# A change to a kernel

A Trainium2 kernel in raw Bass. Each change is traced through the code before it is run; then its result is given, and at the end why.

## The inputs

From the reference program:

~~~python
D_MODEL = 1024
BATCH = 1
SEQ = 512
DEPTH = 2
CTX_LEN = 256
GRID_W = 64
N_EVEN = (DEPTH + 1) // 2
N_ODD = DEPTH // 2
EPS = 1e-6
D_FOURIER = D_MODEL // 2
N_FOURIER_GROUPS = 4
FOURIER_GROUP_DIM = D_FOURIER // N_FOURIER_GROUPS
D_HYENA = D_MODEL // 2
HYENA_EMB_DIM = 33
HYENA_BANDS = (HYENA_EMB_DIM - 1) // 2
HYENA_FILTER_WIDTH = 64
HYENA_TARGET = 1e-2
HYENA_FAST_DECAY_PCT = 0.3
HYENA_SLOW_DECAY_PCT = 1.5
HYENA_MIN_DECAY = math.log(HYENA_TARGET) / HYENA_FAST_DECAY_PCT
HYENA_MAX_DECAY = math.log(HYENA_TARGET) / HYENA_SLOW_DECAY_PCT
MLA_HEADS = 16
Q_LORA_RANK = 256
KV_LORA_RANK = 128
QK_NOPE_DIM = 64
QK_ROPE_DIM = 32
V_HEAD_DIM = 64
QK_HEAD_DIM = QK_NOPE_DIM + QK_ROPE_DIM
ROPE_THETA = 10000.0
Q_BLOCK = 128
D_FF = 2816
N_MEM = 256
DA_HEADS = 4
DA_HEAD_DIM = 64
DA_V_DIM = 2 * DA_HEAD_DIM
DA_WIDTH = DA_HEADS * DA_V_DIM
HG_HEADS = 4
HG_DK = 128
HG_DV = 128
HG_WIDTH = HG_HEADS * HG_DV
HG_CHUNK = 64
HG_MIN_FORGET = 1e-20
MX_HEADS = 4
CONV_W = 3
def setup_inputs(seed=0):
    out = dict(first_inputs(seed))
    for name, value in second_inputs(seed + 1).items():
        if name != "x":
            out[name + "_2"] = value
    return out
def setup_inputs(seed=0):
    import zlib
    import numpy as np
    out = dict(_drawn_inputs(seed))
    spreads = {}
    factors = {'ctx': 3.252,
     'norm1': 7.996,
     'norm2': 33.733,
     'b_mod': 3.244,
     'ffn_conv_b': 64.0,
     'hy_conv_b': 8.0,
     'hy_filt_b1': 8.0,
     'hy_filt_b2': 8.0,
     'hy_filt_b3': 8.0,
     'hy_freq': 8.0,
     'mla_q_a_norm': 63.108,
     'mla_kv_a_norm': 64.0,
     'mla_q_norm': 58.258,
     'mla_k_norm': 64.0,
     'da_lambda_2': 3.129,
     'da_norm_g_2': 33.149,
     'hg_lb_fwd_2': 8.0,
     'hg_lb_bwd_2': 8.0,
     'hg_norm_g_2': 29.293,
     'conv_b_2': 6.651,
     'mem_2': 4.727,
     'w_mem_kv_2': 4.661}
    for name, (base, spread) in spreads.items():
        noise = np.random.default_rng([zlib.crc32(name.encode()), seed]).standard_normal(out[name].shape)
        drawn = base * np.exp(spread * noise) if base else spread * noise
        out[name] = __import__('jax').numpy.asarray(drawn.astype(out[name].dtype))
    for name, factor in factors.items():
        out[name] = (out[name] * factor).astype(out[name].dtype)
    return out
~~~

## The kernel

This version passes the check below. Parts that the changes do not touch are left out, as marked.

~~~python
import math
from contextlib import ExitStack
from functools import partial
import numpy as np
import concourse.bass as bass
from concourse import mybir
ALU = mybir.AluOpType
ACT = mybir.ActivationFunctionType
AX = mybir.AxisListType.X
F32 = mybir.dt.float32
F32R = mybir.dt.float32r
I32 = mybir.dt.int32
U8 = mybir.dt.uint8
D = 1024
S = 512
# ... lines 16 to 19 left out
LN_EPS = 1e-5
# ... lines 21 to 44 left out
    def up(self, *key):
        self.n += 1
        if key:
            assert Steps.counted or key not in self.value, key
            self.value[key] = self.n
        return self.sem, 1
    def at(self, *key):
        if not Steps.counted:
            return self.sem, self.value.get(key, 0)
        return self.sem, self.value[key]
    def now(self):
        return self.sem, self.n
# ... lines 57 to 67 left out
class Banks:
# ... lines 69 to 74 left out
    def take(self, *key):
        b = next(x for x in self.turn if x not in self.kept)
        self.turn.remove(b)
        self.turn.append(b)
        self.former[key], self.holder[b] = self.holder[b], key
        self.place[key] = b
        return b
# ... lines 82 to 89 left out
    def emptied(self, key, steps, *name):
        up = steps.up(*name)
        self.empty[key] = (steps.sem, steps.n)
        return up
    def free(self, *key):
        before = self.former[key]
        if before is None:
            return None, 0
        return self.empty[before] if Steps.counted else (None, 0)
# ... lines 99 to 106 left out
    def wait_ge(self, sem, value):
        if value > self.met.get(id(sem), 0):
            self.met[id(sem)] = value
            self.e.wait_ge(sem, value)
# ... lines 111 to 120 left out
        self.reciprocal, self.memset, self.copy_predicated = e.reciprocal, e.memset, e.copy_predicated
# ... lines 122 to 130 left out
class Ring:
# ... lines 132 to 137 left out
    def raw(self, src, n, parts=128):
# ... lines 139 to 142 left out
    def ask(self, upto):
        while self.asked < min(upto, len(self.splits)):
            src, n = self.splits[self.asked]
# ... lines 146 to 152 left out
        at = self.beside.setdefault(self.n, [])
        if name not in at:
            at.append(name)
    def ap(self, r):
        src, parts, n = self.order[r]
# ... lines 158 to 161 left out
        up = steps.up(*name)
# ... lines 163 to 169 left out
        self.last, self.kt = units[-1][0], units[-1][2]
# ... lines 171 to 175 left out
        for src, n, k0, k1 in srcs:
# ... lines 177 to 180 left out
    def rows(self, src, n0, n1, kt, per=8, k0=0, kind="n"):
# ... lines 182 to 197 left out
def program(nc, dr, out):
    ctx = ExitStack()
    with ctx:
# ... lines 201 to 204 left out
        X = sb("X", [128, 8, S])
# ... lines 206 to 213 left out
        ident = sb("ident", [128, 128])
        ones = sb("ones", [128, 128])
        masks = sb("masks", [128, 5 * 128], U8)
        T = sb("T", [128, NT, 512])
# ... lines 218 to 221 left out
        AR = nc.alloc_sbuf_tensor_at("AR", [128, ARENA], F32, offset=base)
# ... lines 223 to 225 left out
        PS = [ctx.enter_context(nc.psum_tensor(f"ps{i}", [128, 512], F32)) for i in range(8)]
        bank = Banks()
# ... lines 228 to 232 left out
        split, mod, nm, lin, filt, four = (works[x] for x in ("split", "mod", "norm", "lin", "filt", "four"))
# ... lines 234 to 238 left out
        def ps(*key):
            return PS[bank.place[key]]
        def col(name, i, parts=128):
            return pv[0:parts, PCOLS[name] + i:PCOLS[name] + i + 1]
# ... lines 243 to 304 left out
        def rest_to(pool, upto):
            while ring.rest <= min(upto, len(ring.splits) - 1):
# ... lines 307 to 311 left out
                pool.tensor_tensor(WL[:, p % SPLITS, 0:n], ring.ap(r), WH[:, p % SPLITS, 0:n],
                                   ALU.subtract).then_inc(*ring.frees(r, split.g, "low", p))
        def pair_pe(pe, L, ins, pair):
# ... lines 315 to 320 left out
            for k in range(pair[0].kt):
                c = slice(k * 128, k * 128 + 128)
                for g, streams, bs, p in opened:
# ... lines 324 to 326 left out
                    for i, (get, N, ready) in enumerate(streams):
                        o = PS[bs[i]][:, 0:N]
                        xh, xl = get(k)
                        if k == 0:
                            pe.wait_ge(*bank.free(L.name, g.key, i))
                        for done in ready(k):
                            pe.wait_ge(*done)
# ... lines 334 to 338 left out
        def unit_pe(pe, L, g, unit, streams, bs, order=None):
# ... lines 340 to 343 left out
            for k in order:
                c = slice((k - k0) * 128, (k - k0) * 128 + 128)
                high, low = WH[:, p % SPLITS, c], WL[:, p % SPLITS, c]
                first, last = k0 == 0 and k == order[0], k1 == g.kt and k == order[-1]
                for i, (get, N, ready) in enumerate(streams):
                    o = PS[bs[i]][:, 0:N]
                    xh, xl = get(k)
                    if first:
                        pe.wait_ge(*bank.free(L.name, g.key, i))
                    for done in ready(k):
                        pe.wait_ge(*done)
# ... lines 355 to 373 left out
        def token_tiles_pe(pe, L, g, ready):
            bs = [bank.take(L.name, g.key, t) for t in range(4)]
            bank.kept.update(bs)
            for p, k0, k1 in g.units:
                assert ring.next() == p
                pe.wait_ge(*split.g.at("low", p))
                for k in range(k0, k1):
                    c = slice((k - k0) * 512, (k - k0) * 512 + 512)
                    high, low = WH[:, p % SPLITS, c], WL[:, p % SPLITS, c]
                    for done in ready(k):
                        pe.wait_ge(*done)
                    xh, xl = hx(k)
                    for t in range(4):
                        tt = slice(t * 128, t * 128 + 128)
                        if k == 0:
                            pe.wait_ge(*bank.free(L.name, g.key, t))
# ... lines 390 to 402 left out
        def rows_pe(pe, c):
            b = bank.take("mod", c)
            pe.wait_ge(*bank.free("mod", c))
# ... lines 406 to 433 left out
        def adaln_pe(pe, chunks):
            def turned(c):
                b = bank.take("mod_t", c)
                pe.wait_ge(*bank.free("mod_t", c))
# ... lines 438 to 460 left out
        def some_pe(pe, c0, n):
            b = bank.take("mod_n", c0)
            pe.wait_ge(*bank.free("mod_n", c0))
# ... lines 464 to 468 left out
        def some_a(act, c0, n, waits=()):
            for done in waits:
                act.wait_ge(*done)
# ... lines 472 to 482 left out
        def first_sums_a(act, name, src, N, r):
            for k in range(8):
                if k >= 4:
                    act.wait_ge(*nm.v.at("first", name, k - 4 if k > 4 else 1))
                act.activation(T[:, 2 + k % 4 if k else r, 0:N], src(k), ACT.Square).then_inc(*nm.a.up("square", name, k))
        def first_sums_v(dve, name, N, r):
            dve.wait_ge(*nm.a.at("square", name, 0))
            for k in range(1, 8):
                dve.wait_ge(*nm.a.at("square", name, k))
                dve.wait_ge(*nm.v.now())
                dve.tensor_tensor(T[:, r, 0:N], T[:, r, 0:N], T[:, 2 + k % 4, 0:N], ALU.add).then_inc(
                    *nm.v.up("first", name, k))
        def first_sums_pe(pe, name, N, r):
            b = bank.take("sum", name)
# ... lines 497 to 510 stand in the diff
                total_pe(pe, name, 6 + s, N, T[:, 4 + (7 * len(sums) + s) % 2, 0:N], nm.a.at("square", name, 7))
        def gather_g(pool, name, k, acc, src, N, done):
            pool.wait_ge(*done)
            if k == 0:
                pool.tensor_copy(T[:, acc, 0:N], src).then_inc(*nm.g.up("add", name, k))
# ... lines 516 to 521 stand in the diff
                              ALU.add).then_inc(*bank.emptied(("sum", name), nm.v, "ms", name))
        def root_a(act, name, N, r):
            act.wait_ge(*nm.v.at("ms", name))
            act.activation(T[:, r, 0:N], T[:, r, 0:N], ACT.Sqrt).then_inc(*nm.a.up("root", name))
        def inverse_v(dve, name, N, r):
            dve.wait_ge(*nm.a.at("root", name))
            dve.reciprocal(T[:, r, 0:N], T[:, r, 0:N]).then_inc(*nm.v.up("inverse", name))
        class Stream:
            def __init__(self, name, src, N, gain, bias, parts, r=0):
                self.name, self.src, self.N, self.gain, self.bias, self.parts, self.r = name, src, N, gain, bias, parts, r
        def mod_streams(name, i, part, gains):
            res = []
            for s in range(2):
                res.append(Stream(name + "xc"[s], lambda k, s=s: xs[s][:, k, :], (S, SC)[s],
# ... lines 536 to 540 left out
        def in_pool(sts, k, s, inplace):
            return not inplace and (s == 1 if len(sts) == 2 else k % 2 == 1)
        def part_d(sts, j, k, s, inplace):
            return sts[s].src(k) if inplace else T[:, 2 + j % 4, 0:sts[s].N]
        def parts_v(dve, name, sts, inplace=False):
            items = part_items(sts)
            nst = len(sts)
            def low(j):
                k, s = items[j]
                if in_pool(sts, k, s, inplace):
                    return
                hi, lo = sts[s].parts(k)
                dve.wait_ge(*nm.a.at("high", name, j))
# ... lines 554 to 569 stand in the diff
                low(j)
        def parts_a(act, name, sts, inplace=False):
            items = part_items(sts)
            for j, (k, s) in enumerate(items):
                q, d = sts[s], part_d(sts, j, k, s, inplace)
                act.wait_ge(*nm.v.at("scaled", name, j))
                if in_pool(sts, k, s, inplace):
# ... lines 577 to 581 left out
            if inplace:
                for j, (k, s) in enumerate(items):
                    q, d = sts[s], part_d(sts, j, k, s, inplace)
                    act.wait_ge(*nm.v.at("low", name, j))
                    act.activation(d, d, ACT.Identity, bias=q.bias(k)).then_inc(*nm.a.up("kept", name, k))
        def parts_g(pool, name, sts):
            for j, (k, s) in enumerate(part_items(sts)):
                if in_pool(sts, k, s, False):
                    hi, lo = sts[s].parts(k)
                    pool.wait_ge(*nm.a.at("high", name, j))
                    pool.tensor_tensor(lo, part_d(sts, j, k, s, False), hi,
                                       ALU.subtract).then_inc(*nm.g.up("low", name, j))
        def parts_done(name, sts, s, inplace=False):
            return lambda k: [(nm.g if in_pool(sts, k, s, inplace) else nm.v).at("low", name, k * len(sts) + s)]
        def roots_v(dve, sts):
            for q in sts:
                root_v(dve, q.name, q.N, D, q.r, EPS)
            for q in sts:
                inverse_v(dve, q.name, q.N, q.r)
# ... lines 601 to 604 left out
        def norm_a(act, name, sts, c0, n):
            for q in sts:
                root_a(act, q.name, q.N, q.r)
            some_a(act, c0, n, [nm.pe.at("total", q.name) for q in sts])
            parts_a(act, name, sts)
        def ln_sums_a(act, q, n, done):
            act.wait_ge(*done)
            if n >= 2:
                act.wait_ge(*nm.g.at("add", q.name + "2", n - 2))
            act.activation(T[:, 4 + n % 2, :], X[:, n, :], ACT.Square).then_inc(*nm.a.up("square", q.name, n))
        def ln_sums_g(pool, q, n, done):
# ... lines 616 to 641 stand in the diff
            for s in range(nst):
                d = xs[s][:, n, :]
                dve.wait_ge(*split.pe.at("used", g.last))
                dve.scalar_tensor_tensor(d, ps(L.name, g.key, s)[:, 0:(S, SC)[s]],
                                         mods[layer][:, part * 8 + n, s:s + 1], d, ALU.mult, ALU.add).then_inc(
                    *bank.emptied((L.name, g.key, s), lin.v, "res", L.name, g.key, s))
        def residual_a(act, L, g, n, sums):
            for s, name in enumerate(sums):
# ... lines 650 to 653 left out
                act.activation(T[:, 4 + j % 2, 0:(S, SC)[s]], xs[s][:, n, :],
                               ACT.Square).then_inc(*nm.a.up("square", name, n))
        def residual_g(pool, n, sums):
            for s, name in enumerate(sums):
                if n == 7:
                    break
                N = (S, SC)[s]
                gather_g(pool, name, n, 6 + s, T[:, 4 + (n * len(sums) + s) % 2, 0:N], N, nm.a.at("square", name, n))
# ... lines 662 to 674 left out
        def conv_a(act, steps, name, dst, src, w1, b):
            act.activation(dst, src, ACT.Identity, scale=w1, bias=b).then_inc(*steps.up("conv", *name))
# ... lines 677 to 683 left out
        def sine_v(dve, name, dst, src, k, quarter):
            dve.wait_ge(*filt.v.now())
            dve.tensor_scalar(k, src, 1.0 / TWO_PI, 0.25 * quarter, ALU.mult, ALU.add).then_inc(*filt.v.up())
# ... lines 687 to 689 left out
            dve.tensor_scalar(k, k, MAGIC, None, ALU.subtract).then_inc(*filt.v.up())
            dve.wait_ge(*filt.v.now())
            dve.scalar_tensor_tensor(dst, k, -C1, src, ALU.mult, ALU.add).then_inc(*filt.v.up())
# ... lines 693 to 701 left out
        def filter_pe(pe):
            pe.wait_ge(*lds["z"])
            pe.wait_ge(*lds["fw"])
            for li in range(3):
                kp, before = (33, zin) if li == 0 else (64, zt)
                for h, (c0, c1) in enumerate(HALF):
# ... lines 708 to 710 left out
                    pe.wait_ge(*bank.free("filt", li, h))
# ... lines 712 to 716 left out
        def filter_v(dve):
# ... lines 718 to 732 left out
            dve.tensor_tensor(ang, sm[:, 76:80].unsqueeze(2).to_broadcast([128, 4, 8]),
                              sm[:, 68:76].unsqueeze(1).to_broadcast([128, 4, 8]), ALU.mult).then_inc(*filt.v.up())
# ... lines 735 to 800 left out
        def turn_u_pe(pe, s):
# ... lines 802 to 804 left out
            for kt in range(LT):
                b = bank.take("ut", s, kt)
                pe.wait_ge(*bank.free("ut", s, kt))
# ... lines 808 to 819 left out
        def tile_pe(pe, tb, s, kt):
            L, LT = LEN[s]
            for gp in range(2):
                b = bank.take("fa", s, kt, gp)
                pe.wait_ge(*bank.free("fa", s, kt, gp))
# ... lines 825 to 831 left out
            for d in range(2):
                b = bank.take("h", s, kt, d)
                pe.wait_ge(*bank.free("h", s, kt, d))
# ... lines 835 to 840 left out
        def tile_v(dve, s, kt):
# ... lines 842 to 866 left out
            dve.tensor_tensor(hm[s][:, kt, :], T[:, h, :], T[:, h + 1, :], ALU.subtract).then_inc(*hy.v.up("hm", s, kt))
# ... lines 868 to 888 left out
        def four_b_pe(pe, s):
# ... lines 890 to 892 left out
            for kt in range(LT):
# ... lines 894 to 899 left out
                for g in range(4):
                    pe.wait_ge(*bank.free("fb", s, g))
# ... lines 902 to 918 left out
        def four_b_v(dve, s):
            L, LT = LEN[s]
            H = L // 2
            for g in range(4):
# ... lines 923 to 926 left out
                dve.tensor_tensor(y[:, H:L], even, odd_half(s, g), ALU.subtract).then_inc(
                    *bank.emptied(("fb", s, g), four.v, "y", n))
        def sizes_pe(pe):
            b = bank.take("sizes")
            pe.wait_ge(*bank.free("sizes"))
# ... lines 932 to 937 left out
        def sizes_v(dve):
            dve.wait_ge(*hy.pe.at("sizes"))
            dve.reciprocal(sm[:, 192:200], ps("sizes")[:, 0:8]).then_inc(*bank.emptied(("sizes",), hy.v, "rn"))
        def dft_pe(pe, i, which, r):
            s, f = ORDER[i]
            L, LT = LEN[s]
            for j in range(2):
                x = 2 * which + j
                src = ut[s] if which else (hp, hm)[j][s]
# ... lines 947 to 1053 left out
        def idft_a(act, s):
            L = LEN[s][0]
            act.wait_ge(*hy.v.at("rn"))
            for c in range(4):
                act.wait_ge(*hy.pe.at("idft", s, c))
                act.wait_ge(*hy.pe.at("dft", 1 + s, 3, 0))
                act.activation(last_tile(s, c).rearrange("p (t e) -> p e t", e=2),
                               ps("idft", s, c)[:, 0:L].rearrange("p (e t) -> p e t", e=2), ACT.Identity,
                               scale=rn[:, s, c:c + 1]).then_inc(*bank.emptied(("idft", s, c), hy.a, "last", s, c))
# ... lines 1063 to 1363 left out
        def low_rank_a(act):
            for g in L_a.groups:
                cast_to(act, g.last + 2)
                act.wait_ge(*split.pe.at("used", g.last))
                gain = col("mla_q_a_norm", g.key) if g.key < 2 else col("mla_kv_a_norm", 0)
# ... lines 1369 to 1496 left out
        def heads_a(act, n):
# ... lines 1498 to 1509 left out
            for t in range(6):
                act.wait_ge(*mla.pe.at("kv", n, t))
                kv = ps("kv", n, t)[:, :].rearrange("p (h c) -> p h c", h=4)
                act.activation(ktok[:, t, :].rearrange("p (h c) -> p h c", h=4)[:, :, 0:64], kv[:, :, 0:64], ACT.Identity,
                               scale=rkv[:, t:t + 1]).then_inc(*mla.a.up())
                act.activation(VT[n % 2][:, t, :].rearrange("p (h c) -> p h c", h=4), kv[:, :, 64:128], ACT.Identity,
                               scale=rkv[:, t:t + 1]).then_inc(*bank.emptied(("kv", n, t), mla.a, "kv", n, t))
# ... lines 1517 to 1528 left out
            pool.tensor_tensor(squares_of(x), batch(x), batch(x), ALU.mult).then_inc(*mla.g.up("square", n, x))
# ... lines 1530 to 1606 left out
        def lat_scores_pe(pe, i):
# ... lines 1608 to 1610 left out
            for j, (c0, c1) in enumerate(CUTS):
                b = bank.take("ls", i, j)
                pe.wait_ge(*bank.free("ls", i, j))
                pe.matmul(PS[b][:, 0:c1 - c0], QT[n % 2][0:96, h, t * 128:t * 128 + 128], KT[n % 2][0:96, h, c0:c1], True,
                          True).then_inc(*att.pe.up("scores", i, j))
        def lat_max_v(dve, i):
            s8 = sums(i)
            if i >= 4:
                dve.wait_ge(*att.g.at("scaled", i - 4))
# ... lines 1620 to 1626 left out
        def lat_exp_a(act, i):
# ... lines 1628 to 1631 left out
            for j, (c0, c1) in enumerate(CUTS):
                act.activation(Pb[i % 3][:, c0:c1], ps("ls", i, j)[:, 0:c1 - c0], ACT.Exp, bias=s8[:, 2:3],
                               scale=factor(rq, i), accum_out=s8[:, 3 + j:4 + j]).then_inc(
                    *bank.emptied(("ls", i, j), att.a, "exp", i, j))
        def lat_sum_v(dve, i):
# ... lines 1637 to 1640 left out
            dve.reciprocal(s8[:, 5:6], s8[:, 5:6]).then_inc(*att.v.up("sum", i))
        def lat_scale_g(pool, i):
            pool.wait_ge(*att.v.at("sum", i))
            pool.wait_ge(*att.a.at("exp", i, 1))
            pool.tensor_tensor(Pb[i % 3], Pb[i % 3], sums(i)[:, 5:6].to_broadcast([128, 768]), ALU.mult).then_inc(
                *att.g.up("scaled", i))
        def lat_turn_pe(pe, i):
            for x in range(2):
                b = bank.take("lt", i, x)
                pe.wait_ge(*bank.free("lt", i, x))
                pe.wait_ge(*att.g.at("scaled", i))
# ... lines 1652 to 1664 left out
        def lat_values_pe(pe, v, part):
            n, q = v // 4, v // 2
            c0 = v % 2 * 256
            if part == 0 and v % 2 == 0:
                bank.hold("lv", q)
                pe.wait_ge(*bank.free("lv", q))
# ... lines 1671 to 1694 left out
        def lat_low_v(dve, k):
            dve.wait_ge(*trn.a.at("o", k))
            if k < 6:
                dve.tensor_tensor(mixed(k)[1], OT[:, k, :], mixed(k)[0], ALU.subtract).then_inc(*trn.v.up("o", k))
            else:
                dve.tensor_tensor(mixed(k)[1], ps("lv", k)[:, :], mixed(k)[0], ALU.subtract).then_inc(
# ... lines 1701 to 1782 left out
        def scores_pe(pe, A, i):
            for j, kap in enumerate(A.keys(i)):
                b = bank.take("s", A.name, i, j)
                pe.wait_ge(*bank.free("s", A.name, i, j))
                for done in A.ready:
                    pe.wait_ge(*done)
                pe.matmul(PS[b][:, 0:kap.shape[1]], A.q(i), kap, True, True).then_inc(*att.pe.up("scores", A.name, i, j))
        def exp_v(dve, A, i):
# ... lines 1791 to 1796 left out
            if n == 2:
                dve.tensor_scalar(s8[:, 2:3], s8[:, 0:1], s8[:, 1:2], -A.scale, ALU.max, ALU.mult).then_inc(
                    *att.v.up("max", A.name, i))
            else:
                dve.tensor_scalar(s8[:, 2:3], s8[:, 0:1], -A.scale, None, ALU.mult).then_inc(
                    *att.v.up("max", A.name, i))
        def exp_a(act, A, i):
# ... lines 1804 to 1807 left out
            for j, kap in enumerate(A.keys(i)):
                n = kap.shape[1]
                act.activation(A.P[:, i % 2, o:o + n], ps("s", A.name, i, j)[:, 0:n], ACT.Exp, bias=s8[:, 2:3],
                               scale=A.scale, accum_out=s8[:, 3 + j:4 + j]).then_inc(
                    *bank.emptied(("s", A.name, i, j), att.a, "exp", A.name, i, j))
                o += n
        def turn_pe(pe, A, i):
            for x in range(0, A.nk, 4):
                b = bank.take("t", A.name, i, x // 4)
                pe.wait_ge(*bank.free("t", A.name, i, x // 4))
# ... lines 1818 to 1836 left out
        def values_pe(pe, A, i):
            b = bank.take("v", A.name, i)
            pe.wait_ge(*bank.free("v", A.name, i))
# ... lines 1840 to 1846 left out
        def values_v(dve, A, i):
# ... lines 1848 to 1852 left out
            dve.reciprocal(s8[:, 5:6], s8[:, 3:4]).then_inc(*att.v.up())
# ... lines 1854 to 1857 left out
        def plus_v(dve, L, g, n, first, kept):
# ... lines 1859 to 1861 left out
            if first:
                dve.wait_ge(*nm.a.at("kept", kept, n))
                dve.scalar_tensor_tensor(X[:, n, :], X[:, n, :], ALPHA, o, ALU.mult, ALU.add).then_inc(*up)
            else:
                dve.tensor_tensor(X[:, n, :], X[:, n, :], o, ALU.add).then_inc(*up)
        def ln_stream(name, gname, bname, at):
            return Stream(name, lambda k: X[:, k, :], S, lambda k: col(gname, at + k), lambda k: col(bname, at + k), hx)
        def ln_v(dve, q):
# ... lines 1870 to 1876 stand in the diff
        MIX = (MIXD, MIXX, MIXH)
        qt, kt_, vt = buf(0, 4, 512), buf(2048, 4, 512), buf(4096, 4, 512)
        qT2, kT2 = buf(6144, 4, 512), buf(8192, 4, 512)
        scr2 = buf(10240, 512)
# ... lines 1881 to 1886 left out
        def tok_pe(pe, l, ready):
            for g in L_tok[l].groups:
                token_pe(pe, L_tok[l], g, ready)
            for h in range(4):
                for x, (src, dst) in enumerate(((qt, qT2), (kt_, kT2))):
                    b = bank.take("qk", l, h, x)
                    pe.wait_ge(*bank.free("qk", l, h, x))
                    pe.wait_ge(*da.v.at("rotated", l))
                    for t in range(4):
                        m = pe.transpose(PS[b][:, t * 128:t * 128 + 128], src[:, t, h * 128:h * 128 + 128], ident[:, :])
# ... lines 1897 to 1911 left out
        def tok_v(dve, l):
# ... lines 1913 to 1934 left out
            dve.tensor_tensor(sm[:, 78:79], sm[:, 77:78], sm[:, 76:77], ALU.subtract).then_inc(*da.v.up())
# ... lines 1936 to 1941 left out
        def da_pe(pe, l, stage, i):
            h, c = i // 4, (i % 4) * 128
            if stage == 0:
                for d in range(2):
                    b = bank.take("ds", l, i, d)
                    pe.wait_ge(*bank.free("ds", l, i, d))
# ... lines 1948 to 1951 left out
            elif stage == 3:
                b = bank.take("dt", l, i)
                pe.wait_ge(*bank.free("dt", l, i))
# ... lines 1955 to 1958 left out
            elif stage == 4:
                b = bank.take("dv", l, i)
                pe.wait_ge(*bank.free("dv", l, i))
# ... lines 1962 to 1966 left out
        def da_v(dve, l, stage, i):
# ... lines 1968 to 1974 left out
            elif stage == 2:
                dve.wait_ge(*da.a.at("exp", l, i, 1))
                dve.reciprocal(s8[:, 6:8], s8[:, 4:6]).then_inc(*da.v.up())
# ... lines 1978 to 1984 left out
        def da_a(act, l, stage, i):
            s8 = st[:, (i % 4) * 8:(i % 4) * 8 + 8]
            if stage == 1:
# ... lines 1988 to 1992 left out
                for d, Pc in ((0, P0), (1, P1)):
                    act.activation(Pc[:, i % 3, :], ps("ds", l, i, d)[:, :], ACT.Exp, bias=s8[:, 2 + d:3 + d], scale=0.125,
# ... lines 1995 to 2000 left out
                act.copy(PT2[:, i % 2, :], ps("dt", l, i)[:, :]).then_inc(
                    *bank.emptied(("dt", l, i), da.a, "flip", l, i))
            elif stage == 4:
                h = i // 4
# ... lines 2005 to 2012 stand in the diff
                r = ring.raw(dr["w_mk"][l][n], 1024)
                pe.wait_ge(*ring.landed(r))
# ... lines 2015 to 2023 stand in the diff
                    k = 2 * q + j
                    for t in range(2):
                        pe.wait_ge(*bank.free("mv", l, t))
                        m = pe.matmul(PS[bs[t]][:, :], CX[:, k, t * 128:t * 128 + 128],
                                      ring.ap(r)[:, j * 512:j * 512 + 512], k == 0, k == 7)
                m.then_inc(*ring.frees(r, mem.pe, "mv", l, q))
# ... lines 2030 to 2037 left out
        def mem_pe(pe, l, ready):
            if l == 0:
                mem_values_pe(pe, l)
                yield
            for g in L_mq[l].groups:
                linear_pe(pe, L_mq[l], lambda g: [(hx, S, ready)], groups=[g])
# ... lines 2044 to 2110 left out
        def totals(half, slot, h, odd):
            step = 2048 // half
            at = TOTS[half] + slot * step + h * (512 // half) + odd
            first = AR[:, at:at + 1]
            return first, step
        def other_halves(half, h, query):
            first, step = totals(half, 1 if query else 0, h, 1)
            return bass.AP(tensor=first.tensor, offset=first.offset,
                           ap=[first.ap[0], [2, 256 // half], [step - 1, 2], [0, half]])
        def bounds_v(dve, l):
            for d, name in enumerate(("hg_lb_fwd_2", "hg_lb_bwd_2")):
# ... lines 2122 to 2126 left out
                dve.tensor_tensor(e0, a[0], m, ALU.subtract).then_inc(*hg.v.up())
                dve.tensor_tensor(e1, a[1], m, ALU.subtract).then_inc(*hg.v.up("lb", l, d))
# ... lines 2129 to 2131 left out
                dve.reciprocal(m, m).then_inc(*hg.v.up())
# ... lines 2133 to 2142 left out
                dve.tensor_tensor(lb, lb, e0, ALU.subtract).then_inc(*hg.v.up())
# ... lines 2144 to 2165 left out
        def totals_v(dve, l, first, last):
            for n in range(first, last):
# ... lines 2168 to 2174 left out
                else:
                    src = AR[:, former:former + 2 * w].rearrange("p (x s) -> p x s", s=2)
                    dve.wait_ge(*hg.v.now())
                    dve.tensor_tensor(AR[:, at:at + w], src[:, :, 0], src[:, :, 1], ALU.mult).then_inc(*hg.v.up())
# ... lines 2179 to 2200 left out
        HV_TILES = (2, 2, 2, 2, 2, 2, 2, 1, 1)
        def units_at(l, at):
            first, last = sum(HV_TILES[:at]), sum(HV_TILES[:at + 1])
# ... lines 2204 to 2237 left out
        def equal_pe(pe, l, h):
            b = bank.take("eq", l, h)
            pe.wait_ge(*bank.free("eq", l, h))
# ... lines 2241 to 2249 left out
        def level_pe(pe, l, lev, h):
            half = 1 << lev
            b = bank.take("lev", l, lev, h)
            pe.wait_ge(*bank.free("lev", l, lev, h))
# ... lines 2254 to 2343 left out
        def far_pe(pe, l, h):
            for side in range(2):
                b = bank.take("far", l, h, side)
                pe.wait_ge(*bank.free("far", l, h, side))
# ... lines 2348 to 2365 left out
        def recur_out_pe(pe, l, h):
            b = bank.take("ho", l, h)
            pe.wait_ge(*bank.free("ho", l, h))
# ... lines 2369 to 2376 left out
        def recur_out_a(act, l, h):
            act.wait_ge(*hg.pe.at("out", l, h))
            act.activation(T[:, h, :], ps("ho", l, h)[:, :], ACT.Square).then_inc(*hg.a.up("squared", l, h))
# ... lines 2380 to 2399 left out
        def gain_v(dve, l, h):
# ... lines 2401 to 2403 left out
            dve.tensor_tensor(x3, x3, rows[:, g0:g0 + 128].unsqueeze(1).to_broadcast([128, 4, 128]), ALU.mult).then_inc(
# ... lines 2405 to 2407 left out
        def finish_v(dve, l, h):
# ... lines 2409 to 2413 left out
            dve.tensor_scalar(s, s, 1.0 / 128, EPS, ALU.mult, ALU.add).then_inc(*hg.v.up("ms", l, h))
            yield
            dve.wait_ge(*hg.a.at("root", l, h))
            dve.reciprocal(s, s).then_inc(*hg.v.up())
# ... lines 2418 to 2425 left out
        def finish_a(act, l, h):
            yield
            s = sizes_of(h)
            act.wait_ge(*hg.v.at("ms", l, h))
            act.activation(s, s, ACT.Sqrt).then_inc(*hg.a.up("root", l, h))
        def mixed(k):
            return FR[:, k, 0, :], FR[:, k, 1, :]
        def mix_turn_pe(pe, l, k):
            b = bank.take("mix", l, k)
            pe.wait_ge(*bank.free("mix", l, k))
# ... lines 2436 to 2450 left out
        def mix_low_v(dve, l, k):
            dve.wait_ge(*trn.a.at("mix", l, k))
            dve.tensor_tensor(mixed(k)[1], ps("mix", l, k)[:, :], mixed(k)[0],
                              ALU.subtract).then_inc(*bank.emptied(("mix", l, k), trn.v, "mix", l, k))
# ... lines 2455 to 2494 left out
        ln_in = ln_stream("ln_in", "ln_in_g_2", "ln_in_b_2", 0)
        ln_1 = [ln_stream(f"ln1_{l}", "ln1_g_2", "ln1_b_2", 8 * l) for l in range(2)]
        ln_2 = [ln_stream(f"ln2_{l}", "ln2_g_2", "ln2_b_2", 8 * l) for l in range(2)]
        ins_of = [ln_in, ln_2[0]]
        def tensor(pe):
            pe.wait_ge(*lds["ident"])
            pe.wait_ge(*st0.g.at("ones"))
# ... lines 2502 to 2504 left out
            for s, name in enumerate(("n0x", "n0c")):
                first_sums_pe(pe, name, (S, SC)[s], s)
# ... lines 2507 to 2519 left out
            low_rank_pe(pe)
            latent_pe(pe)
            mla_out_pe(pe)
            ring.here("mem0")
# ... lines 2524 to 2530 stand in the diff
                diff(lambda stage, i: da_pe(pe, l, stage, i), mem_pe(pe, l, ready))
                A = mem_attention(l)
                memory(lambda stage, i: (scores_pe, Nothing(), turn_pe, values_pe)[stage](pe, A, i), iter(()))
                recur_in_pe(pe, l, ready)
                hv = hv_pe(pe, l, ready)
                recurrence(lambda at: [next(hv) for _ in range(HV_TILES[at])], lambda h: equal_pe(pe, l, h), lambda lev, h: level_pe(pe, l, lev, h),
                           lambda h: far_pe(pe, l, h), lambda h: recur_out_pe(pe, l, h), lambda h: iter(()),
                           lambda k: mix_turn_pe(pe, l, k))
# ... lines 2539 to 2550 stand in the diff
            dve.tensor_reduce(pick[:, :], ident[:, :].rearrange("p (g s) -> p s g", g=4), AX,
                              ALU.add).then_inc(*mod.v.up("pick"))
            dve.wait_ge(*lds["masks"])
            dve.tensor_copy(masks[:, :], buf(20480, 640).bitcast(I32)).then_inc(*st0.v.up("masks"))
# ... lines 2555 to 2578 left out
            ln_v(dve, ln_in)
            for l in range(2):
# ... lines 2581 to 2588 left out
                           lambda h: finish_v(dve, l, h), lambda k: mix_low_v(dve, l, k))
                mix_v(dve, l, ins_of[l].name)
                ln_v(dve, ln_1[l])
                ffb_v(dve, l, ln_1[l].name)
# ... lines 2593 to 2603 stand in the diff
            act.activation(cs[:, :, 0], pv[:, PCOLS["c"]:PCOLS["c"] + 8], ACT.Silu).then_inc(*mod.a.up())
            act.activation(cs[:, :, 1], pv[:, PCOLS["c_ctx"]:PCOLS["c_ctx"] + 8], ACT.Silu).then_inc(*mod.a.up("cond"))
            act.wait_ge(*lds["x"])
            first_sums_a(act, "n0x", lambda k: X[:, k, :], S, 0)
            act.wait_ge(*lds["cx"])
            act.wait_ge(*nm.v.at("first", "n0x", 7))
# ... lines 2610 to 2614 left out
            for q in sts:
                root_a(act, q.name, q.N, q.r)
# ... lines 2617 to 2633 left out
            last_ffn_a(act, L_ffn1, ln_in, lambda j, n: col("ffn_conv_w", 66 + 22 * j + n),
                       lambda n: col("ffn_conv_b", 22 + n), False)
            ln_a(act, ln_in)
            mem_keys_a(act, 0)
            for l in range(2):
# ... lines 2639 to 2647 left out
                mix_a(act, l, ln_1[l])
                ln_a(act, ln_1[l])
                if l == 0:
                    mem_keys_a(act, 1)
                ffb_a(act, l)
# ... lines 2653 to 2659 stand in the diff
                    *nm.a.up("last", k))
        def gpsimd(pool):
            pool.memset(cs[:, :, :], 0.0).then_inc(*st0.g.up("zero"))
            pool.memset(ones[:, :], 1.0).then_inc(*st0.g.up("ones"))
# ... lines 2664 to 2676 left out
            last_ffn_g(pool, L_ffn1, ln_in)
            for l in range(2):
# ... lines 2679 to 2685 left out
                mix_g(pool, l, ln_1[l])
                last_ffn_g(pool, L_ffb[l], ln_2[l])
        def sync(sp):
            sp.dma_start(pv[:, :], dr["pv"]).then_inc(*lds["pv"])
            sp.dma_start(ident[:, :], dr["ident"]).then_inc(*lds["ident"])
            sp.dma_start(X[:, :, :], dr["xT"]).then_inc(*lds["x"])
            sp.dma_start(CX[:, :, :], dr["ctxT"]).then_inc(*lds["cx"])
            sp.dma_start(buf(20480, 640).bitcast(I32), dr["masks"]).then_inc(*lds["masks"])
            for r in range(len(ring.order) + 1):
# ... lines 2695 to 2708 left out
                if r < len(ring.order):
                    src, parts, n = ring.order[r]
                    if r >= SLOTS:
                        sp.wait_ge(*ring.freed[r - SLOTS])
                    sp.dma_start(ring.ap(r), src).then_inc(ring.landed(r)[0], 16)
            for k in range(0, 8, 2):
                sp.wait_ge(*nm.a.at("last", k + 1))
                sp.dma_start(out[:, k:k + 2, :], X[:, k:k + 2, :]).then_inc(s_out, 16)
# ... lines 2717 to 2804 left out
        K, N = w.shape[-2:]
# ... lines 2806 to 2809 left out
        K, N = w.shape[-2:]
# ... lines 2811 to 2866 left out
~~~

## The check

Each version is built for the chip and then run in the instruction-level simulator with its race detector on. The run must end, and the outputs must be finite and agree with the reference within bounds. A version can fail by a data race, a semaphore race, a deadlock, NaN or inf, wrong values, a read of memory that it has not written, or a refusal by the build. The simulator fills memory that was never written with NaN and refuses most reads of bytes that still belong to an earlier tile.

## Change 1, to the kernel above

~~~diff
--- before.py
+++ after.py
@@ -497,14 +497,13 @@
             pe.wait_ge(*bank.free("sum", name))
             pe.wait_ge(*nm.v.at("first", name, 7))
             pe.matmul(PS[b][:, 0:N], ones[:, :], T[:, r, 0:N], True, True).then_inc(*nm.pe.up("total", name))
-        def total_pe(pe, name, acc, N, last, done, bname="sum"):
-            b = bank.take(bname, name)
-            pe.wait_ge(*bank.free(bname, name))
+        def total_pe(pe, name, acc, N, last, done):
+            b = bank.take("sum", name)
+            pe.wait_ge(*bank.free("sum", name))
             pe.wait_ge(*nm.g.at("add", name, 6))
             pe.matmul(PS[b][:, 0:N], ones[:, :], T[:, acc, 0:N], True, False)
             pe.wait_ge(*done)
-            pe.matmul(PS[b][:, 0:N], ones[:, :], last, False, True).then_inc(
-                *nm.pe.up("total" if bname == "sum" else "mean", name))
+            pe.matmul(PS[b][:, 0:N], ones[:, :], last, False, True).then_inc(*nm.pe.up("total", name))
         def totals_pe(pe, sums):
             for s, name in enumerate(sums):
                 N = (S, SC)[s]
@@ -516,6 +515,20 @@
             else:
                 pool.wait_ge(*nm.g.at("add", name, k - 1))
                 pool.tensor_tensor(T[:, acc, 0:N], T[:, acc, 0:N], src, ALU.add).then_inc(*nm.g.up("add", name, k))
+        def quarters_pe(pe, b, at, src, N, first, last):
+            w = N // 4
+            for g in range(4):
+                m = pe.matmul(PS[b][32 * g:32 * g + 32, at:at + w], ones[:, 0:32], src[:, g * w:g * w + w], first, last)
+            return m
+        def whole_pe(pe, name, N, at):
+            w = N // 4
+            b = bank.take("whole", name)
+            pe.wait_ge(*bank.free("whole", name))
+            pe.wait_ge(*nm.v.at("inverse", name))
+            for g in range(4):
+                m = pe.matmul(PS[b][:, g * w:g * w + w], ones[32 * g:32 * g + 1, :], T[32 * g:32 * g + 1, 0, at:at + w],
+                              True, True)
+            m.then_inc(*nm.pe.up("whole", name))
         def root_v(dve, name, N, DD, r, eps):
             dve.wait_ge(*nm.pe.at("total", name))
             dve.tensor_scalar(T[:, r, 0:N], ps("sum", name)[:, 0:N], 1.0 / DD, eps, ALU.mult,
@@ -554,16 +567,19 @@
                 dve.scalar_tensor_tensor(lo, part_d(sts, j, k, s, inplace), sts[s].bias(k), hi, ALU.add,
                                          ALU.subtract).then_inc(*nm.v.up("low", name, j))
             for q in sts:
-                dve.wait_ge(*nm.v.at("inverse", q.name))
+                dve.wait_ge(*(nm.pe.at("whole", q.name) if inplace else nm.v.at("inverse", q.name)))
             dve.wait_ge(*nm.v.now())
             for j, (k, s) in enumerate(items):
                 if inplace:
-                    dve.wait_ge(*nm.g.at("off", sts[0].name, k))
+                    dve.wait_ge(*(nm.v if k < OFF else nm.g).at("off", sts[0].name, k))
                 if j >= 4 and not inplace:
                     dve.wait_ge(*(nm.g if in_pool(sts, *items[j - 4], inplace) else nm.v).at("low", name, j - 4))
                 q = sts[s]
-                dve.scalar_tensor_tensor(part_d(sts, j, k, s, inplace), q.src(k), q.gain(k), T[:, q.r, 0:q.N], ALU.mult,
-                                         ALU.mult).then_inc(*nm.v.up("scaled", name, j))
+                root = ps("whole", q.name)[:, :] if inplace else T[:, q.r, 0:q.N]
+                up = nm.v.up("scaled", name, j) if k < 7 or not inplace else bank.emptied(("whole", q.name), nm.v, "scaled",
+                                                                                          name, j)
+                dve.scalar_tensor_tensor(part_d(sts, j, k, s, inplace), q.src(k), q.gain(k), root, ALU.mult,
+                                         ALU.mult).then_inc(*up)
                 if j >= nst:
                     low(j - nst)
             for j in range(len(items) - nst, len(items)):
@@ -616,26 +632,47 @@
             if n < 7:
                 gather_g(pool, q.name, n, 6, X[:, n, :], S, done)
                 gather_g(pool, q.name + "2", n, 7, T[:, 4 + n % 2, :], S, nm.a.at("square", q.name, n))
+        OFF = 2
         def ln_pe(pe, q, done):
-            total_pe(pe, q.name, 6, S, X[:, 7, :], done, "mean")
-            total_pe(pe, q.name + "2", 7, S, T[:, 5, :], nm.a.at("square", q.name, 7))
+            name = q.name
+            mean, first, second = (bank.take(x, name) for x in ("mean", "first", "sum"))
+            for x in ("mean", "first", "sum"):
+                pe.wait_ge(*bank.free(x, name))
+            pe.wait_ge(*nm.g.at("add", name, 6))
+            pe.matmul(PS[mean][:, :], ones[:, :], T[:, 6, :], True, False)
+            quarters_pe(pe, first, 0, T[:, 6, :], S, True, False)
+            pe.wait_ge(*nm.g.at("add", name + "2", 6))
+            quarters_pe(pe, second, 0, T[:, 7, :], S, True, False)
+            pe.wait_ge(*done)
+            quarters_pe(pe, first, 0, X[:, 7, :], S, False, True).then_inc(*nm.pe.up("first total", name))
+            pe.matmul(PS[mean][:, :], ones[:, :], X[:, 7, :], False, True).then_inc(*nm.pe.up("mean", name))
+            pe.wait_ge(*nm.a.at("square", name, 7))
+            quarters_pe(pe, second, 0, T[:, 5, :], S, False, True).then_inc(*nm.pe.up("total", name))
+        def off_v(dve, q, k):
+            dve.wait_ge(*nm.a.at("mean", q.name))
+            up = nm.v.up("off", q.name, k) if k < OFF - 1 else bank.emptied(("mean", q.name), nm.v, "off", q.name, k)
+            dve.scalar_tensor_tensor(X[:, k, :], ps("mean", q.name)[:, :], -1.0 / D, X[:, k, :], ALU.mult,
+                                     ALU.add).then_inc(*up)
         def spread_v(dve, q):
-            mean = ps("mean", q.name)[:, :]
-            dve.wait_ge(*nm.a.at("mean", q.name))
-            dve.scalar_tensor_tensor(T[:, 2, :], mean, 1.0 / D, T[:, 1, :], ALU.mult, ALU.mult).then_inc(
-                *bank.emptied(("mean", q.name), nm.v))
+            t = T[:, 0, 0:128]
+            dve.wait_ge(*nm.a.at("square of mean", q.name))
+            dve.wait_ge(*nm.pe.at("total", q.name))
+            dve.scalar_tensor_tensor(t, ps("sum", q.name)[:, 0:128], 1.0 / D, T[:, 2, 0:128], ALU.mult,
+                                     ALU.subtract).then_inc(*bank.emptied(("sum", q.name), nm.v))
             dve.wait_ge(*nm.v.now())
-            dve.wait_ge(*nm.pe.at("total", q.name + "2"))
-            dve.scalar_tensor_tensor(T[:, 0, :], ps("sum", q.name + "2")[:, :], 1.0 / D, T[:, 2, :], ALU.mult,
-                                     ALU.subtract).then_inc(*bank.emptied(("sum", q.name + "2"), nm.v))
-            dve.wait_ge(*nm.v.now())
-            dve.tensor_scalar(T[:, 0, :], T[:, 0, :], 0.0, LN_EPS, ALU.max, ALU.add).then_inc(*nm.v.up("ms", q.name))
-            inverse_v(dve, q.name, S, 0)
+            dve.tensor_scalar(t, t, 0.0, LN_EPS, ALU.max, ALU.add).then_inc(*nm.v.up("ms", q.name))
+            off_v(dve, q, 0)
+            dve.wait_ge(*nm.a.at("root", q.name))
+            dve.reciprocal(t, t).then_inc(*nm.v.up("inverse", q.name))
+            off_v(dve, q, 1)
         def mean_a(act, q):
+            act.wait_ge(*nm.pe.at("first total", q.name))
+            act.activation(T[:, 2, 0:128], ps("first", q.name)[:, 0:128], ACT.Square, scale=1.0 / D).then_inc(
+                *bank.emptied(("first", q.name), nm.a, "square of mean", q.name))
             act.wait_ge(*nm.pe.at("mean", q.name))
             act.mul(T[:, 1, :], ps("mean", q.name)[:, :], 1.0 / D).then_inc(*nm.a.up("mean", q.name))
         def ln_g(pool, q):
-            for k in range(8):
+            for k in range(OFF, 8):
                 pool.wait_ge(*nm.a.at("mean", q.name))
                 pool.tensor_tensor(X[:, k, :], X[:, k, :], T[:, 1, :], ALU.subtract).then_inc(*nm.g.up("off", q.name, k))
         def residual_v(dve, L, g, n, part, layer, nst):
@@ -1870,7 +1907,7 @@
             spread_v(dve, q)
             parts_v(dve, q.name, [q], True)
         def ln_a(act, q):
-            root_a(act, q.name, S, 0)
+            root_a(act, q.name, 128, 0)
             parts_a(act, q.name, [q], True)
         flat = CX[:, :, :].rearrange("p a b -> p (a b)").rearrange("p (a b) -> p a b", a=4)
         MIXD, MIXX, MIXH = buf(20480, 4, 512), buf(22528, 4, 512), flat
@@ -2005,8 +2042,10 @@
                 act.wait_ge(*da.pe.at("values", l, i))
                 act.copy(MIXD[:, i % 4, h * 128:h * 128 + 128], ps("dv", l, i)[:, 0:128]).then_inc(
                     *bank.emptied(("dv", l, i), da.a, "out", l, i))
-        def mem_keys_pe(pe, l):
+        def mem_keys_pe(pe, l, between):
             for n in range(4):
+                if n == 1:
+                    between()
                 b = bank.take("mk", l, n)
                 pe.wait_ge(*bank.free("mk", l, n))
                 pe.wait_ge(*lds[f"mem{l}"])
@@ -2015,9 +2054,11 @@
                 for k in range(8):
                     m = pe.matmul(PS[b][:, 0:SC], ring.ap(r)[:, k * 128:k * 128 + 128], CX[:, k, :], k == 0, k == 7)
                 m.then_inc(*ring.frees(r, mem.pe, "mk", l, n))
-        def mem_values_pe(pe, l):
+        def mem_values_pe(pe, l, between=lambda: None):
             bs = [bank.take("mv", l, t) for t in range(2)]
             for q in range(4):
+                if q == 1:
+                    between()
                 r = ring.raw(dr["w_mv"][l][0][q], 1024)
                 pe.wait_ge(*ring.landed(r))
                 for j in range(2):
@@ -2524,7 +2565,7 @@
             sts = mod_streams("n3", 1, 3, "norm2")[0:1]
             ffn_pe(pe, L_ffn1, lambda s: parts_done("n3", sts, s))
             ln_pe(pe, ln_in, lin.v.at("res", L_ffn1.name, L_ffn1.groups[-1].key, 0))
-            mem_keys_pe(pe, 0)
+            mem_keys_pe(pe, 0, lambda: whole_pe(pe, ln_in.name, S, 0))
             for l in range(2):
                 ready = parts_done(ins_of[l].name, [ins_of[l]], 0, True)
                 tok_pe(pe, l, ready)
@@ -2539,12 +2580,15 @@
                 mix_pe(pe, l)
                 ln_pe(pe, ln_1[l], lin.v.at("res", L_mix[l].name, 7, 0))
                 if l == 0:
-                    mem_keys_pe(pe, 1)
+                    mem_keys_pe(pe, 1, lambda: whole_pe(pe, ln_1[0].name, S, 0))
+                else:
+                    whole_pe(pe, ln_1[1].name, S, 0)
                 ready1 = parts_done(ln_1[l].name, [ln_1[l]], 0, True)
                 ffn_pe(pe, L_ffb[l], lambda s: ready1)
                 ln_pe(pe, ln_2[l], lin.v.at("res", L_ffb[l].name, L_ffb[l].groups[-1].key, 0))
                 if l == 0:
-                    mem_values_pe(pe, 1)
+                    mem_values_pe(pe, 1, lambda: whole_pe(pe, ln_2[0].name, S, 0))
+            whole_pe(pe, ln_2[1].name, S, 0)
         def vector(dve):
             dve.wait_ge(*lds["pv"])
             dve.wait_ge(*lds["ident"])
@@ -2593,11 +2637,12 @@
                 if l == 0:
                     ln_v(dve, ln_2[l])
             spread_v(dve, ln_2[1])
-            dve.wait_ge(*nm.v.now())
+            dve.wait_ge(*nm.pe.at("whole", ln_2[1].name))
             for k in range(8):
-                dve.wait_ge(*nm.g.at("off", ln_2[1].name, k))
-                dve.scalar_tensor_tensor(X[:, k, :], X[:, k, :], col("ln2_g_2", 8 + k), T[:, 0, :], ALU.mult,
-                                         ALU.mult).then_inc(*nm.v.up("last", k))
+                dve.wait_ge(*(nm.v if k < OFF else nm.g).at("off", ln_2[1].name, k))
+                up = nm.v.up("last", k) if k < 7 else bank.emptied(("whole", ln_2[1].name), nm.v, "last", k)
+                dve.scalar_tensor_tensor(X[:, k, :], X[:, k, :], col("ln2_g_2", 8 + k), ps("whole", ln_2[1].name)[:, :],
+                                         ALU.mult, ALU.mult).then_inc(*up)
         def scalar(act):
             act.wait_ge(*lds["pv"])
             act.wait_ge(*st0.g.at("zero"))
@@ -2653,7 +2698,7 @@
                 if l == 0:
                     ln_a(act, ln_2[l])
                     mem_values_a(act, 1)
-            root_a(act, ln_2[1].name, S, 0)
+            root_a(act, ln_2[1].name, 128, 0)
             for k in range(8):
                 act.wait_ge(*nm.v.at("last", k))
                 act.activation(X[:, k, :], X[:, k, :], ACT.Identity, bias=col("ln2_b_2", 8 + k)).then_inc(
~~~

### Trace

1. The hunks in order.
- `total_pe` loses `bname`; bank key "sum", semaphore key "total".
- New `quarters_pe` (four matmuls, 32 output partitions each) and `whole_pe` (bank "whole", four matmuls with one contraction row each, key `nm.pe` "whole").
- `parts_v`, in place: waits on "whole", reads `ps("whole")` as root, empties that bank at k = 7; "off" comes from `nm.v` for k < OFF.
- `OFF = 2`; `ln_pe` takes banks "mean", "first", "sum"; new `off_v`; `spread_v` shrinks to `T[:, 0, 0:128]`; `mean_a` gains a Square into `T[:, 2, 0:128]`; `ln_g` starts at k = 2.
- `ln_a`: root over 128 columns.
- `mem_keys_pe` and `mem_values_pe` gain a `between` call at trip 1.
- `tensor`: one `whole_pe` after each of the five `ln_pe`.
- Final part of `vector` reads `ps("whole")`; final `root_a` over 128 columns.

2. `total_pe`. The remaining caller `totals_pe` used the default "sum", so bank key and "total" key are unchanged. The old keys `name + "2"` for "total" and "sum" go from producer and from `spread_v` together.

3. `quarters_pe` with N = 512, w = 128, at = 0. g = 0 writes partitions 0..31, columns 0..127 from tokens 0..127. g = 1 writes 32..63 from tokens 128..255. g = 3 writes 96..127 from tokens 384..511. Stationary `ones[:, 0:32]` is 128 rows by 32 columns, all 1.0 from the memset that `tensor` awaits through `st0.g.at("ones")`. Does the start flag on g = 1 clear the bits of g = 0? The Trainium skill, "PSUM — Partial Sum Buffer", gives the zero region as the bank times the quadrants written, so each g clears only its own quadrant. The second call with `False, True` accumulates correctly. The same page allows different column tiles into one bank at once. "mean", "first" and "sum" are three successive `take` results, so three distinct banks.

4. Waits of `ln_pe`. `T[:, 6]` is read after `nm.g.at("add", name, 6)`, `T[:, 7]` after `("add", name + "2", 6)`, `X[:, 7]` after `done`, `T[:, 5]` after `("square", name, 7)`; 4 + 7 % 2 = 5 agrees with `ln_sums_a`. All three `bank.free` waits stand before the first matmul.

5. Values in `spread_v`. Quadrant g of "first" holds the sum over D for tokens 128g..128g+127; Square with scale 1/D gives mean squared. `t = sum/D - T[:, 2]` is the variance, same layout, all 128 partitions written. One PSUM tensor input only. DVE waits for "square of mean" and "total"; ACT waits for "first total". Then max and eps behind `nm.v.now()`, Sqrt behind "ms", reciprocal behind "root". `mean_a` must run before `root_a` on ACT; its call site is left out, and the old `spread_v` needed that order too since "ms" followed "mean".

6. `off_v`. It writes `X[:, 0]` and `X[:, 1]` after `nm.a.at("mean")`. That follows PE "mean", which follows `("add", name, 6)` on Pool, whose chain covers the reads of `X[:, 0]` and `X[:, 1]`. ACT's Squares of those slices are covered by `("add", name + "2", 6)`, awaited by PE before the "mean" matmul. ACT's read of the mean bank ends before DVE's, so `bank.emptied(("mean", ...))` at k = 1 covers both. In `parts_v` the `nm.v.now()` wait and "off" waits order the later reads.

7. Bank for "whole" inside `mem_values_pe`. `bs` takes two banks that are not shown entering `kept`. `take` returns the first of `turn` and moves it to the end. With eight banks the order is mean, first, sum, mv0, mv1, then "whole" gets a sixth bank, distinct from mv0 and mv1 unless three or more banks are kept. Its former holder belongs to the FFN and is emptied earlier. Afterwards "whole" is emptied by "scaled" j = 7 on DVE, which needs only Pool's "off" and ACT's "high"; neither waits on later PE work in the printed lines. `cast_to` and the ring bodies are left out. No cycle shows.

8. Reuse of `T[:, 0]`. The next write to `t` comes after the next "total", far behind DVE's wait on "whole", which marks the end of PE's read. The removed `inverse_v`'s wait on "root" and its key "inverse" reappear inline.

9. `whole_pe`, operands. g = 0: `ones[0:1, :]`, `T[0:1, 0, 0:128]` into columns 0..127 on all 128 partitions. g = 1: partition 32, columns 128..255. g = 2: partition 64, columns 256..383. g = 3: partition 96, columns 384..511. The Trainium skill, "TensorE: Matmul & The Clock Gate", takes the row position from the operands' start partition and lists 0, 32, 64, 96, so the operands are legal. The values are right: row 32g holds the inverse roots of tokens 128g onward. Each matmul has start and stop, nothing accumulates, so cleared bits do no harm.

10. `whole_pe`, neighbours on PE. The four matmuls sit in four different row tiles, (0, 0), (32, 0), (64, 0), (96, 0), and all write `PS[b]` on all four quadrants. Does anything order them? The loop holds no wait and no increment; only the last has `m.then_inc(*nm.pe.up("whole", name))`. The tensor page says matmuls start and end in program order, but also that those in distinct row groups run concurrently, starting about 4 ns apart. Order of start and end is therefore not exclusion. The Trainium skill, "PSUM — Partial Sum Buffer", states that different row tiles cannot access one bank at the same time, that software must synchronise them, that disjoint columns do not help, and that two such writes raise the collision error at four or more fp32 columns. Here each writes 128 columns. This is an unordered bank conflict between g = 0 and g = 1.

11. When it is met. The first `whole_pe` runs at n = 1 of `mem_keys_pe(pe, 0, ...)`, after `ln_pe(pe, ln_in, ...)`, and four more calls repeat it. The missing order lies in the instruction stream itself, on every schedule.

12. Final section. DVE waits on "whole", then "off" for each k; k = 0, 1 from `nm.v`, k = 2..7 from Pool; k = 7 empties the bank and keeps the key "last" that ACT awaits. This part holds.

13. Weighing. Values, waits and bank turns close in steps 2 to 8 and 12. The one fault found is step 10: four row-tile writes into one PSUM bank with no semaphore between them, certain from the first layer norm on. The forecast is a PSUM bank conflict, reported as a data race.

Verdict before the run: it fails with a data race (chance of passing: 22 in 100).

### Result

The version failed with a data race.

~~~text
PsumBankConflict: PSUM bank conflict (core 0): PE WRITE(ps2) and the earlier PE WRITE(ps2) both use PSUM bank 2, partitions 0-31, and nothing orders them: the earlier instruction is PE instruction #7701 and engine PE is only synchronized with PE instructions through #7692. PSUM collision: two Tensor Engine matmuls from different row tiles (stationary operands at SBUF partitions 0 and 32, tiling mode 32x128) write the same PSUM bank quadrant (partitions 0-127 and 0-127) without ordering. The PE array runs different row tiles of one tiling mode concurrently; on trn2 this is NRT error 1004 (PSUM_COLLISION) at 4 or more fp32 columns per matmul and silently wrong sums at 1-2 columns.
Prior Instruction I-9996 :  PE Matmult wait:S[norm_vector]>=124 out=[dt.float32@ps2_set:[[512, 128], [1, 128]]] in=[dt.float32@T_set:[[4096, 1], [1, 128]], dt.float32@ones_set:[[128, 1], [1, 128]]] start_tensor_calc=True stop_tensor_calc=True tile_size=(32, 128) tile_position=(0, 0) 
Current Instruction I-9997 :  PE Matmult out=[dt.float32@ps2_set+128:[[512, 128], [1, 128]]] in=[dt.float32@T_set+131072:[[4096, 1], [1, 128]], dt.float32@ones_set+4096:[[128, 1], [1, 128]]] start_tensor_calc=True stop_tensor_calc=True tile_size=(32, 128) tile_position=(32, 0) 
~~~

## Trying a fix

Step 10 found this fault. I-9996 and I-9997 are trips g = 0 and g = 1 of `whole_pe`, at tile positions (0, 0) and (32, 0), both writing bank 2. The repair must make each later row tile wait for its predecessor's completion, in that shared helper.

~~~diff
--- before.py
+++ after.py
@@ -527,4 +527,7 @@
             pe.wait_ge(*nm.v.at("inverse", name))
             for g in range(4):
+                if g:
+                    m.then_inc(*nm.pe.up())
+                    pe.wait_ge(*nm.pe.now())
                 m = pe.matmul(PS[b][:, g * w:g * w + w], ones[32 * g:32 * g + 1, :], T[32 * g:32 * g + 1, 0, at:at + w],
                               True, True)
~~~

Each of g = 1, 2, 3 now waits for a completion increment attached to the matmul before it, so no two row tiles meet in the bank; all five calls share the cure. `quarters_pe` uses column tiles and needs none. The three unnamed counts per call shift later values of `nm.pe`, which waits look up by key. The waits depend only on earlier PE work, so no cycle arises. A fault hidden behind the first collision remains the main risk. Chance of passing: 82 in 100.

The patched version passed the check.

The run confirms that completion waits between the row tiles of `whole_pe` satisfy the check, and that no second fault lay behind this one there; the patched version was not run on a chip. The patch cures the fault: each added wait separates two tiles that need it. A wait was not the only possible repair, as the try had it: row tiles that write separate banks would need none. It gives up the overlap of the four row tiles and keeps the rest of the change, including `quarters_pe`, as it stood.

## Why change 1 failed

The deciding rule is on the PSUM page that step 10 cites: different row tiles of one tiling mode may not write one bank quadrant unordered, even at disjoint columns. A chip would be harmed too. Before the change these lines had no row tiles: `total_pe` multiplies all 128 rows of `ones[:, :]`, so the total came out on every partition, and DVE read the inverse root straight from `T`.

The trace in hindsight. Step 10 decided it, and step 11 rightly placed the fault in the instruction stream. Step 8 is false in one claim: the next write to `t` does not always come after the next "total", since `recur_out_a` writes `T[:, h, :]`, for h = 0 the same bytes, between `ln_in` and `ln_1[0]`. That write waits on `hg.pe.at("out", l, h)`, which PE raises after `whole_pe`, so no fault follows. Step 7 sets its bound too low: with three banks kept, "whole" reuses the bank of "mean", and it meets mv0 or mv1 only with six or more kept. Steps 3 (its three distinct banks), 5 and 7 rested on left-out lines (the call site of `mean_a`, the contents of `kept`, `cast_to`); the patched version keeps that code unchanged and passes, which settles these doubts for the simulator. It also keeps `quarters_pe`, so step 3 on column tiles holds there. The message does not name which `whole_pe` call failed; the first, as step 11 says, is likely. The trace named no second fault, and the run showed none.

To carry over. When a change adds matmuls whose operands start at different 32-partition offsets with few contraction rows, list each one's row tile and its PSUM bank and quadrants. Two different row tiles of one tiling mode writing one bank quadrant need a wait or an explicit drain between them, or separate banks, whatever columns they write.
